# A change to a kernel

A Trainium2 kernel in raw Bass. Each change is traced through the code before it is run; then its result is given, and at the end why.

## The inputs

From the reference program:

~~~python
D_MODEL = 1024
BATCH = 1
SEQ = 512
DEPTH = 2
CHUNK = 64
Q_BLOCK = 128
N_A_LAYERS = DEPTH // 2
N_B_LAYERS = DEPTH - N_A_LAYERS
CONV_WIDTH = 31
D_FF = 4 * D_MODEL
N_HEADS = 8
QK_NOPE_DIM = 128
QK_ROPE_DIM = 64
QK_HEAD_DIM = QK_NOPE_DIM + QK_ROPE_DIM
V_HEAD_DIM = 128
Q_LORA_RANK = 384
KV_LORA_RANK = 256
ROPE_BASE = 10000.0
RMS_EPS = 1e-6
LN_EPS = 1e-5
DEPTH_2 = 1
DN_HEADS = 4
DN_HEAD_DIM = 128
DN_WIDTH = DN_HEADS * DN_HEAD_DIM
DN_QKV_WIDTH = 3 * DN_WIDTH
DN_CONV = 4
DN_CHUNK = 64
SWA_HEADS = 8
SWA_KV_HEADS = 2
SWA_HEAD_DIM = 64
SWA_GROUP = SWA_HEADS // SWA_KV_HEADS
SWA_WIDTH = SWA_HEADS * SWA_HEAD_DIM
SWA_KV_WIDTH = SWA_KV_HEADS * SWA_HEAD_DIM
WINDOW = 128
SWA_BLOCK = 128
REL_BUCKETS = 32
REL_MAX_DIST = 128
N_BRANCHES = 2
D_FF_2 = ((8 * D_MODEL // 3 + 255) // 256) * 256
D_IN = DN_QKV_WIDTH + DN_WIDTH + 2 * DN_HEADS + SWA_WIDTH + 2 * SWA_KV_WIDTH + N_BRANCHES * D_MODEL
EPS = 1e-6
_drawn_inputs = setup_inputs
def setup_inputs(seed=0):
    out = dict(first_inputs(seed))
    for name, value in second_inputs(seed + 1).items():
        if name != "x":
            out[name + "_2"] = value
    return out
def setup_inputs(seed=0):
    import zlib
    import numpy as np
    out = dict(_drawn_inputs(seed))
    spreads = {}
    factors = {'conv_b_pw1': 2.763,
     'conv_ln_b': 2.687,
     'mla_q_norm_g': 3.72,
     'attn_norm_2': 8.0,
     'dn_out_norm_2': 8.0,
     'swa_q_norm_2': 8.0,
     'swa_k_norm_2': 8.0,
     'swa_sinks_2': 200.0,
     'rel_bias_2': 23.291,
     'ffn_norm_2': 7.877}
    for name, (base, spread) in spreads.items():
        noise = np.random.default_rng([zlib.crc32(name.encode()), seed]).standard_normal(out[name].shape)
        drawn = base * np.exp(spread * noise) if base else spread * noise
        out[name] = __import__('jax').numpy.asarray(drawn.astype(out[name].dtype))
    for name, factor in factors.items():
        out[name] = (out[name] * factor).astype(out[name].dtype)
    return out
~~~

## The kernel

This version passes the check below. Parts that the changes do not touch are left out, as marked.

~~~python
import math
from contextlib import ExitStack
import concourse.bass as bass
from concourse import mybir
from concourse.alu_op_type import AluOpType as ALU
F32 = mybir.dt.float32
F32R = mybir.dt.float32r
ACT = mybir.ActivationFunctionType
AX_X = mybir.AxisListType.X
P = 128
SEQ = 512
TT = SEQ // P
D = 1024
DT = D // P
D_FF = 4096
FF_BLOCKS = D_FF // D
TAPS = 31
PAD = TAPS - 1
PE_TAPS, POOL_TAPS = 4, 7
DVE_TAPS = TAPS - PE_TAPS - POOL_TAPS
LAST_TAPS = 4
HALF_CHAIN = DVE_TAPS // 4
# ... lines 23 to 36 left out
for _name, _n in (("ident", P), ("ident_more", P // 2), ("ones", P), ("half_ones", P), ("inv_mask", 6 * P),
# ... lines 38 to 70 left out
STAGES = ([("mix0_pre", 8, 8), ("ln", 8, 8), ("kv", 2, 2), ("q", 3, 3), ("attn2", 0, 8)]
# ... lines 72 to 75 left out
STAGE_NO, SQUARES0, READS0, SQUARES, STAT_BANKS, ROOTS_BEFORE, READS_BEFORE = {}, {}, {}, {}, {}, {}, {}
_a = _b = 0
_last = {}
for _i, (_name, _n, _r) in enumerate(STAGES):
    STAGE_NO[_name], SQUARES0[_name], READS0[_name], SQUARES[_name] = _i, _a, _b, _n
# ... lines 81 to 88 left out
for _name, _n in (("mix0_pre", 8), ("ln", 8), ("kv", 2), ("q", 3), ("heads", 8), ("attn2", 8), ("swa", 4), ("dn", 4)):
# ... lines 90 to 100 left out
def build(nc, A, out):
    ctx = ExitStack()
    with ctx:
        def sb(name, shape, dt=F32):
            return ctx.enter_context(nc.sbuf_tensor(name, shape, dt))
        def sem(name):
            return ctx.enter_context(nc.semaphore(name))
# ... lines 108 to 111 left out
        xh = sb("xh", [P, DT, SEQ], F32R)
        xl = sb("xl", [P, DT, SEQ], F32R)
        hh = sb("hh", [P, DT, SEQ], F32R)
        hl = sb("hl", [P, DT, SEQ], F32R)
        Y = sb("Y", [P, DT, SEQ])
        Z = sb("Z", [P, 16, SEQ])
        E = sb("E", [P, 6, SEQ])
        SQ = sb("SQ", [P, 2, SEQ])
        NT = sb("NT", [P, 2, SEQ])
        RS = sb("RS", [P, SEQ])
        K = sb("K", [P, N_CONST])
# ... lines 123 to 129 stand in the diff
            return K[:, a:b]
        def cols(name):
            a, b = COLS[name]
            return small[:, a:b]
        def col(name, i):
            return small[:, COLS[name][0] + i:COLS[name][0] + i + 1]
        ident, ones, half_ones = map(const, ("ident", "ones", "half_ones"))
        def vec(name, i=0):
            return PV[:, VEC[name] + i:VEC[name] + i + 1]
        eps_rms, eps_ln = small[:, 0:1], small[:, 1:2]
# ... lines 140 to 143 left out
        pool_sum, TAP_BANK, ODD_BANK = (E[:, 0, :], E[:, 1, :]), (6, 7), (4, 5)
        product = [E[:, 2 + i % 4, :] for i in range(POOL_TAPS)]
# ... lines 146 to 154 left out
        UNIT_SCORE, UNIT_TURN, UNIT_OUT = (5, 4), 6, 7
        dn_square = (E[:, 5, :], RS[:, :])
# ... lines 157 to 201 left out
        def bcast_heads(m):
            return m.unsqueeze(1).to_broadcast([P, DN_H, P])
        raw_loaded = [sem("raw_loaded_even"), sem("raw_loaded_odd")]
        hi_ready, lo_ready, chunk_done = sem("hi_ready"), sem("lo_ready"), sem("chunk_done")
        pair_free = [sem("pair_free_even"), sem("pair_free_odd")]
        ones_loaded, vecs_loaded, onehot_loaded = sem("ones_loaded"), sem("vecs_loaded"), sem("onehot_loaded")
        consts_loaded, x_loaded = sem("consts_loaded"), [sem(f"x_loaded_{i}") for i in range(DT // 2)]
        eps_ready, pads_zeroed, y_zeroed = sem("eps_ready"), sem("pads_zeroed"), sem("y_zeroed")
        dve_step, act_step = sem("dve_step"), sem("act_step")
        post_sq, post_added, evac_half, half_done, post_summed, post_root, scaled, resid_half = map(
            sem, ("post_sq", "post_added", "evac_half", "half_done", "post_summed", "post_root", "scaled",
                  "resid_half"))
        pre_hi, pre_lo, q_hi, q_lo, pre_sq, pre_added, pre_summed, pre_root = map(
            sem, ("pre_hi", "pre_lo", "q_hi", "q_lo", "pre_sq", "pre_added", "pre_summed", "pre_root"))
        squares_ready, squares_summed = sem("squares_ready"), sem("squares_summed")
        root_ready, root_read = sem("root_ready"), sem("root_read")
        split_hi, split_done = sem("split_hi"), sem("split_done")
        first_hi, first_lo, squares_added = sem("first_hi"), sem("first_lo"), sem("squares_added")
# ... lines 220 to 228 stand in the diff
        rel_summed, rel_copied, rel_stored, bias_loaded, rel_ones = map(
            sem, ("rel_summed", "rel_copied", "rel_stored", "bias_loaded", "rel_ones"))
        rotated, roped = sem("rotated"), sem("roped")
        scores_ready, max_ready, probs_ready, probs_scaled, probs_turned, probs_back, pv_done = map(
            sem, ("scores_ready", "max_ready", "probs_ready", "probs_scaled", "probs_turned", "probs_back",
                  "pv_done"))
        slot_done, slot_free, z_free, dn_sq, dn_summed, dn_root, dn_normed = map(
            sem, ("slot_done", "slot_free", "z_free", "dn_sq", "dn_summed", "dn_root", "dn_normed"))
        ba_ready, softplus_in, softplus_out, decay_ready, decay_summed, decay_exps, beta_exp_ready = map(
            sem, ("ba_ready", "softplus_in", "softplus_out", "decay_ready", "decay_summed", "decay_exps",
                  "beta_exp_ready"))
        dn_taps_done, dn_silu_ready = sem("dn_taps_done"), sem("dn_silu_ready")
        spread_ready, rows_summed, products_ready, tokens_turned = map(
            sem, ("spread_ready", "rows_summed", "products_ready", "tokens_turned"))
        row_exp_ready, diffs_ready, decays_ready, a_ready, qk_ready, qe_ready, tok_ready = map(
            sem, ("row_exp_ready", "diffs_ready", "decays_ready", "a_ready", "qk_ready", "qe_ready", "tok_ready"))
        a_turned, at_ready, level_p, level_m, level_qr, level_t, wu_ready, wu_copied = map(
            sem, ("a_turned", "at_ready", "level_p", "level_m", "level_qr", "level_t", "wu_ready", "wu_copied"))
        ws_ready, new_ready, sum_ready, o_ready, o_copied, state_ready, out_scaled, out_turned = map(
            sem, ("ws_ready", "new_ready", "sum_ready", "o_ready", "o_copied", "state_ready", "out_scaled", "out_turned"))
        merged_hi, gate_scaled, hidden_raw = map(sem, ("merged_hi", "gate_scaled", "hidden_raw"))
        z_ready = sem("z_ready")
        gated_ready, merged_ready, side_gate, side_clamped, side_gated, branch_stored, branch_loaded = map(
            sem, ("gated_ready", "merged_ready", "side_gate", "side_clamped", "side_gated", "branch_stored",
# ... lines 253 to 271 left out
        def post_gain(i):
            name, at = (("mix_post", 0), ("ffn_post", 0), ("mix_post", DT), ("ffn_post", DT))[i]
            return lambda j: vec(name, at + j)
# ... lines 275 to 281 left out
        def rs_pair(tok=slice(0, SEQ)):
            return RS[:, tok].unsqueeze(1).to_broadcast([P, 2, tok.stop - tok.start])
# ... lines 284 to 298 left out
        def _(sp):
            def load(c, h=0):
                p, w = c % 2, WIDTH[c]
                if c >= 2:
                    sp.wait_ge(lo_ready, h * 2 + (c - 1))
# ... lines 304 to 308 left out
            n = CONST_COLS["ones"][1]
# ... lines 310 to 320 left out
            for c, n in runs(2, N_CHUNK, (START["pw2"] + 2, START["ffn_0"] + 4, START["ffn_1"] + 4)
                              + tuple(range(START["side"] + 4, START["side"] + 13))):
                if START["side"] + 4 <= c < START["side"] + 12:
                    j = c - START["side"] - 4
                    emptied(sp, START["side"] + j)
                    sp.dma_start(branch_scratch.ap()[j], RS[:, :]).then_inc(branch_stored, 16)
# ... lines 327 to 333 left out
                if c == START["pw2"] + 2:
                    sp.wait_ge(conv_ready, DT)
                    sp.dma_start(onehot, A["onehot"]).then_inc(onehot_loaded, 16)
                if c == START["ffn_0"] + 4:
                    sp.wait_ge(rel_copied, 1)
                    sp.dma_start(rel_scratch.ap(), rel_rows.unsqueeze(1).to_broadcast(
# ... lines 340 to 360 left out
        def _(pool):
            def rest(c, h=0):
                p, w = c % 2, WIDTH[c]
                pool.wait_ge(hi_ready, h * 2 + (c + 1))
                if c >= 2:
                    pool.wait_ge(chunk_done, h * 2 + (c - 1))
                pool.tensor_tensor(wlo[:, p, 0:w], wraw[:, p, 0:w], whi[:, p, 0:w],
                                   ALU.subtract).then_inc(lo_ready, 1)
            def add_products(j, h=0):
                for i in range(1, POOL_TAPS):
                    pool.wait_ge(products_scaled, h * (2 * POOL_TAPS) + (j * POOL_TAPS + i + 1))
                    if i > 1:
# ... lines 373 to 380 stand in the diff
                for j in range(2):
                    rest(2 + j, h)
                    add_products(j, h)
            def shift(j):
                pool.wait_ge(conv_ready, j + 1)
                pool.tensor_tensor(Y[:, j, :], Y[:, j, :], RS[:, :], ALU.subtract).then_inc(tile_shifted, 1)
            rest(DT)
            add_products(DT - 2)
            pool.wait_ge(shift_ready, 1)
# ... lines 390 to 398 stand in the diff
                if n > 3:
                    with pool.Fori(0, n // 2) as h:
                        rest(c, h)
                        rest(c + 1, h)
                    if n % 2:
                        rest(c + n - 1)
                else:
                    for k in range(n):
                        rest(c + k)
        @block.scalar
        def _(act):
            steps = [0]
            def step(ins):
                steps[0] += 1
                ins.then_inc(act_step, 1)
                act.wait_ge(act_step, steps[0])
            def head(c, h=0):
                if isinstance(h, int) and c + 2 * h >= N_CHUNK:
                    return
                p = c % 2
                w = WIDTH[c + 2 * h] if isinstance(h, int) else CW
                act.wait_ge(raw_loaded[p], h * 16 + 16 * (c // 2 + 1))
                if c >= 2:
                    act.wait_ge(chunk_done, h * 2 + (c - 1))
                act.activation(whi[:, p, 0:w], wraw[:, p, 0:w], ACT.Copy).then_inc(hi_ready, 1)
            def square(stage, src, j=0):
                at = SQUARES0[stage] + j
                if at >= 2:
                    act.wait_ge(squares_summed, at - 1)
                act.activation(SQ[:, at % 2, :], src, ACT.Square).then_inc(squares_ready, 1)
            def root(stage, n_feat, eps):
                sums, rt = STAT_BANKS[stage]
                act.wait_ge(squares_summed, SQUARES0[stage] + SQUARES[stage])
                if READS_BEFORE[stage]:
                    act.wait_ge(root_read, READS_BEFORE[stage])
                step(act.activation(ps[:, rt, :], ps[:, sums, :], ACT.Ln, scale=1.0 / n_feat, bias=eps))
# ... lines 435 to 440 left out
            def split_heads(name, dst, n=8, j0=0):
                for j in range(j0, j0 + n):
                    act.wait_ge(root_read, READS0[name] + j + 1)
                    act.activation(dst(j), NT[:, (SPLIT0[name] + j) % 2, :], ACT.Copy).then_inc(split_hi, 1)
            def root_table():
                act.preload_act_table_set("natural_log_exp_and_others")
            def boundary(i):
# ... lines 448 to 456 left out
                def post_root_of(half):
                    act.wait_ge(post_summed, 2 * i + half + 1)
                    step(act.activation(POST[half], POST[half], ACT.Ln, scale=1.0 / D, bias=eps_rms))
                    act.activation(POST[half], POST[half], ACT.Exp, scale=-0.5).then_inc(post_root, 1)
                def high(s, j, half):
                    (name, at, hi, _), hi_sem, _, _ = pre_norms(i)[s]
                    act.wait_ge(resid_half, DT * i + DT // 2 * half + j // 2 + 1)
                    act.activation(hi[:, j, TOK[half]], resid[:, j, TOK[half]], ACT.Copy,
                                   scale=vec(name, at + j)).then_inc(hi_sem, 1)
# ... lines 466 to 470 left out
                for m in range(2):
                    c = last - 3 + m
                    head(c + 2)
# ... lines 474 to 478 left out
                    if m == 0 and i == MIX0:
                        act.wait_ge(rel_summed, 1)
                        act.activation(rel_rows, ps[0:SW_H, 6, 0:RELW], ACT.Copy).then_inc(rel_copied, 1)
# ... lines 482 to 485 left out
                head(last + 1)
# ... lines 487 to 489 left out
                head(last + 2)
# ... lines 491 to 500 left out
                if i == FFN0:
                    for j in range(DT):
                        high(1, j, 1)
                    head(last + 3)
                pre_squares(1)
            def pre_root_of(i):
                act.wait_ge(pre_summed, i + 1)
                sums = ps[:, PRE_SUMS[i], :]
                step(act.activation(sums, sums, ACT.Ln, scale=1.0 / D, bias=eps_rms))
                act.activation(RS[:, :], sums, ACT.Exp, scale=-0.5).then_inc(pre_root, 1)
                if i == FFN1:
                    act.activation(ps[:, ROOT, :], sums, ACT.Exp, scale=-0.5).then_inc(root_ready, 1)
# ... lines 513 to 518 left out
            def first_weights(c, half):
# ... lines 520 to 522 left out
                return act.activation(whi[:, c, w], wraw[:, c, w], ACT.Copy)
            first_weights(0, 0).then_inc(first_hi, 1)
            root("mix0_pre", D, eps_rms)
# ... lines 526 to 535 left out
            def tap_weights(j, h=0):
                if not isinstance(h, int) or j + 2 * h >= 2:
                    act.wait_ge(pe_taps_done, h * 2 + (j - 1))
                for k in range(PE_TAPS):
                    ins = act.activation(diag[j % 2][k], ident, ACT.Copy, scale=tap(k, j, h))
# ... lines 541 to 547 left out
            def conv_products(j, h=0):
                gated(act, j, h)
                for i in range(POOL_TAPS):
                    if i >= 4:
                        act.wait_ge(products_added, h * (2 * POOL_TAPS - 2) +
                                    (j * (POOL_TAPS - 1) + max(1, i - 4)))
                    elif i == 0 and not (isinstance(h, int) and j == 0):
                        act.wait_ge(products_added, h * (2 * POOL_TAPS - 2) + j * (POOL_TAPS - 1))
                    src = shifted(PE_TAPS + i, j, h)
                    act.activation(product[i].unsqueeze(1), src.unsqueeze(1) if isinstance(h, int) else src, ACT.Copy,
                                   scale=tap(PE_TAPS + i, j, h)).then_inc(products_scaled, 1)
            tap_weights(0)
            tap_weights(1)
# ... lines 561 to 568 stand in the diff
            with act.Fori(1, DT // 2 - 1) as h:
                for j in range(2):
                    tap_weights(j, h)
                    sigmoid(j, h)
                    head(c0 + j + 2, h)
                    conv_products(j, h)
            for j in range(2):
# ... lines 576 to 582 stand in the diff
                conv_products(j, DT // 2 - 1)
            root_table()
            for j in range(DT):
# ... lines 586 to 595 stand in the diff
            base = SPLIT0["ln"]
            for j in range(DT):
                act.wait_ge(root_read, READS0["ln"] + j + 1)
                if j >= 2:
                    act.wait_ge(split_done, base + j - 1)
                step(act.activation(NT[:, (base + j) % 2, :], Y[:, j, :], ACT.Silu,
                                    scale=vec("ln_g", j), bias=vec("ln_b", j)))
                act.activation(hh[:, j, :], NT[:, (base + j) % 2, :], ACT.Copy).then_inc(split_hi, 1)
            root_table()
            c0 = START["pw2"]
            boundary(MIX0)
            def ffn(layer):
                c0 = START[f"ffn_{layer}"]
                def block_of(b, n=8):
                    for j in range(n):
# ... lines 611 to 619 left out
                        if not (isinstance(b, int) and b == 0 and j == 0):
                            head(c + 2, b * 4)
                head(c0 + 2)
# ... lines 623 to 629 left out
            def copy_pair(c, dst):
                multiplied(act, c)
                act.activation(dst, ps[:, pair(c):pair(c) + 2, :], ACT.Copy).then_inc(pair_free[c % 2], 1)
# ... lines 633 to 637 left out
            head(c0 + 3)
# ... lines 639 to 642 left out
            head(c0 + 4)
# ... lines 644 to 647 left out
            head(c + 2)
            square("q", E[:, 5, :], 2)
            copy_pair(c + 1, Z[:, 2:4, :])
            head(c + 3)
            root("q", Q_LORA, eps_rms)
            split_heads("q", lambda j: xh[:, 2 + j, :], 1)
            head(c + 4)
# ... lines 655 to 657 left out
            head(c + 5)
            for m in range(6):
                copy_pair(START["uq"] + m, (SQ[:, :, :], rope_raw)[m] if m < 2 else Y[:, 2 * m - 4:2 * m - 2, :])
                head(START["uq"] + m + 2)
            act.wait_ge(roped, 5)
            for m in range(4):
                c = START["uv"] + m
                multiplied(act, c)
                act.activation(V[:, :, m * 256:(m + 1) * 256],
                               ps[:, pair(c):pair(c) + 2, :].rearrange("p b (t n) -> p (b t) n", n=256),
                               ACT.Copy).then_inc(pair_free[c % 2], 1)
                if m < 2:
                    head(c + 2)
            head(START["wo"])
            head(START["wo"] + 1)
            def attend(n_keys, scale, group, dst):
                def back(it):
# ... lines 675 to 678 left out
                    act.activation(SQ[:, it % 2, 0:nk], ps[:, TURN[it % 2], 0:nk], ACT.Copy).then_inc(probs_back, 1)
                def output(g):
                    act.wait_ge(pv_done, group * (g + 1))
                    act.activation(dst(g), ps[:, OUTPUT[g % 2], :], ACT.Copy).then_inc(split_hi, 1)
# ... lines 683 to 697 left out
            head(START["sq"] + 1)
# ... lines 699 to 704 left out
            head(START["sv_ba"])
# ... lines 706 to 710 left out
            head(START["qkv"])
# ... lines 712 to 719 left out
            act.activation(sv_tok.rearrange("p (b t n) -> p b t n", t=2, n=P), sv_ba[:, :, :, 0:P],
                           ACT.Copy).then_inc(pair_free[c % 2], 1)
            def beta_and_softplus():
                step(act.activation(cols("beta"), cols("beta"), ACT.Exp, scale=-1.0))
                step(act.activation(cols("beta"), cols("beta"), ACT.Ln, bias=1.0))
                act.activation(cols("beta"), cols("beta"), ACT.Exp, scale=-1.0).then_inc(ba_ready, 1)
                step(act.activation(cols("soft"), cols("dt_in"), ACT.Abs))
                step(act.activation(cols("soft"), cols("soft"), ACT.Exp, scale=-1.0))
                act.activation(soft_sum, cols("soft"), ACT.Ln, bias=1.0)
                act.activation(cols("a_exp"), cols("a_log"), ACT.Exp).then_inc(softplus_out, 1)
            def decays():
                act.wait_ge(decay_summed, 1)
                act.activation(cols("cum"), ps[:, STAT, 0:16], ACT.Copy)
                act.activation(cols("rev_exp"), ps[:, STAT, 16:32], ACT.Exp)
                act.activation(cum_exp, ps[:, STAT, 0:16], ACT.Exp).then_inc(decay_exps, 1)
            def unit_exps(u):
# ... lines 736 to 739 left out
                for h in range(2):
                    at = ps[:, UNIT_SCORE[u % 2], h * 2 * P:h * 2 * P + unit_keys(u)]
                    ins = act.activation(at, at, ACT.Exp, bias=unit_col("neg_max", u, h),
                                         accum_out=unit_col("row_sum", u, h))
                ins.then_inc(probs_ready, 1)
            def unit_back(u):
# ... lines 746 to 748 left out
                act.activation(unit_halves(SQ[:, u % 2, :], u), unit_halves(ps[:, UNIT_TURN, :], u),
                               ACT.Copy).then_inc(probs_back, 1)
            def unit_output(j):
                act.wait_ge(pv_done, UNIT0 + 4 * (j + 1))
                act.activation(hh[:, 4 + j, :], ps[:, UNIT_OUT, :], ACT.Copy).then_inc(split_hi, 1)
            def z_copy(s):
# ... lines 755 to 759 left out
                act.activation(Z[:, s, :], ps[:, slot_bank(s), :], ACT.Copy).then_inc(
# ... lines 761 to 804 left out
            def copy_out(n):
                r = other_rows(n)
                act.wait_ge(o_ready, n + 1)
                act.activation(out_tile(n // 2)[r], by_head(ps[r, WS, :]), ACT.Copy).then_inc(o_copied, 1)
# ... lines 809 to 821 left out
            def side_sigmoid(j):
# ... lines 823 to 825 left out
                act.activation(RS[:, :], RS[:, :], ACT.Exp, scale=-1.0).then_inc(side_gated, 1)
            for t in range(TT):
# ... lines 828 to 846 left out
                act.activation(a_turn, ps[:, A_TURN, :], ACT.Copy).then_inc(at_ready, 1)
# ... lines 848 to 856 left out
                act.activation(vb_u(t), by_head(ps[:, U_BANK, :]), ACT.Copy).then_inc(wu_copied, 1)
# ... lines 858 to 869 left out
            for i in range(DN_H):
                act.wait_ge(gated_ready, i + 1)
                act.activation(hh[:, 4 + i, :], ps[:, OUT_TURN + i, :], ACT.Copy).then_inc(split_hi, 1)
# ... lines 873 to 875 left out
            for m in range(4):
# ... lines 877 to 881 left out
                act.activation(xh[:, 2 * m:2 * m + 2, :], ps[:, pair(c):pair(c) + 2, :], ACT.Copy).then_inc(merged_hi, 1)
# ... lines 883 to 885 left out
            def out_boundary():
                last = LAST[OUT]
                (name, at, hi, _), hi_sem, _, _ = pre_norms(OUT)[0]
# ... lines 889 to 893 left out
                def high(j, half):
                    added(j // 2, half)
                    act.activation(hi[:, j, TOK[half]], resid[:, j, TOK[half]], ACT.Copy,
                                   scale=vec(name, at + j)).then_inc(hi_sem, 1)
# ... lines 898 to 918 left out
            head(START["ffn_2"] + 2)
            pre_root_of(OUT)
            for c0, n, k0 in gated_blocks():
                for j in range(n):
# ... lines 923 to 926 left out
                    if c > START["ffn_2"]:
                        head(c + 2)
                    act.wait_ge(hidden_raw, k0 + j + 1)
                    act.activation(in_form(c, hh[:, j, :]), value, ACT.Copy).then_inc(hidden_hi, 1)
                for j in range(n, n + 4):
                    multiplied(act, c0 + j)
                    head(c0 + j + 2)
        @block.vector
        def _(dve):
            steps = [0]
            def step(ins):
                steps[0] += 1
                ins.then_inc(dve_step, 1)
                dve.wait_ge(dve_step, steps[0])
            def take_root(stage):
                dve.wait_ge(root_ready, STAGE_NO[stage] + 1)
            def norm_split(name, src, gain, hi, lo, n=8, between=None):
# ... lines 944 to 947 left out
                def rest(j):
                    dve.wait_ge(split_hi, base + j + 1)
                    dve.tensor_tensor(lo(j), NT[:, (base + j) % 2, :], hi(j), ALU.subtract).then_inc(split_done, 1)
                for j in range(n):
# ... lines 952 to 955 left out
                    dve.scalar_tensor_tensor(out=NT[:, (base + j) % 2, :], in0=src(j), scalar=gain(j),
                                             in1=ps[:, ROOT, :], op0=ALU.mult, op1=ALU.mult).then_inc(root_read, 1)
                    if j:
                        rest(j - 1)
                rest(n - 1)
            def weights_low(c):
                p, w = c % 2, WIDTH[c]
                dve.wait_ge(hi_ready, c + 1)
                dve.wait_ge(lo_ready, c)
                multiplied(dve, c - 2)
                dve.tensor_tensor(wlo[:, p, 0:w], wraw[:, p, 0:w], whi[:, p, 0:w], ALU.subtract).then_inc(lo_ready, 1)
            def boundary(i, full, evacuate):
# ... lines 968 to 982 left out
                def low(s, j, half):
                    (name, at, hi, lo), hi_sem, lo_sem, base = pre_norms(i)[s]
                    dve.wait_ge(hi_sem, base + DT * half + j + 1)
                    dve.scalar_tensor_tensor(out=lo[:, j, TOK[half]], in0=resid[:, j, TOK[half]], scalar=vec(name, at + j),
                                             in1=hi[:, j, TOK[half]], op0=ALU.mult,
                                             op1=ALU.subtract).then_inc(lo_sem, 1)
                for m in range(2):
# ... lines 990 to 995 left out
                    if m:
                        step(ins)
# ... lines 998 to 1002 left out
                for n in range(2):
                    ins = dve.tensor_tensor(presum[:, TOK[0]], presum[:, TOK[0]], sq_half[:, n, :], ALU.add)
                    if n == 0:
                        step(ins)
# ... lines 1007 to 1050 left out
                for half in range(2):
                    dve.wait_ge(pre_sq, DT * i + DT // 2 * (half + 1))
                    for n in (4, 2, 1):
                        ins = dve.tensor_tensor(Z[:, 0:n, TOK[half]], Z[:, 0:n, TOK[half]], Z[:, n:2 * n, TOK[half]],
                                                ALU.add)
                        if n > 1:
                            step(ins)
# ... lines 1058 to 1066 left out
            for m in range(1, DT // 2):
                dve.wait_ge(squares_ready, 2 * m + 2)
                step(dve.tensor_tensor(Y[:, 0:2, :], Y[:, 0:2, :], Y[:, 2 * m:2 * m + 2, :], ALU.add))
            dve.tensor_tensor(Y[:, 0, :], Y[:, 0, :], Y[:, 1, :], ALU.add).then_inc(squares_added, 1)
            def first_weights_low(c, w, ready, done):
                ready()
                dve.tensor_tensor(wlo[:, c, w], wraw[:, c, w], whi[:, c, w], ALU.subtract).then_inc(done, 1)
            def between_splits(j):
                if j == 0:
                    first_weights_low(0, slice(0, CW // 2), lambda: dve.wait_ge(first_hi, 1), first_lo)
                if j == 3:
                    first_weights_low(0, slice(CW // 2, CW), lambda: dve.wait_ge(hi_ready, 1), lo_ready)
            norm_split("mix0_pre", lambda j: resid[:, j, :], lambda j: vec("mix_pre", j),
                       lambda j: xh[:, j, :], lambda j: xl[:, j, :], between=between_splits)
            first_weights_low(1, slice(0, CW), lambda: dve.wait_ge(hi_ready, 2), lo_ready)
            def gate(j, h=0):
                dve.wait_ge(gate_ready, h * 2 + (j + 1))
                at = j % 2
                if isinstance(h, int):
                    dst, bias_ = U[:, 2 * h + j:2 * h + j + 1, PAD:UW], vec("b_pw1", 2 * h + j)
                else:
# ... lines 1088 to 1094 stand in the diff
                k = TAPS - taps + (2 * m + chain if taps == DVE_TAPS else even * chain + m)
                x = shifted(k, j, h)
                if isinstance(h, int):
                    x = x.unsqueeze(1)
                was = acc
                if m:
# ... lines 1101 to 1106 stand in the diff
                last = chain and m == taps - even - 1
                dve.scalar_tensor_tensor(out=NT[:, at:at + 1, :] if last else acc, in0=x, scalar=tap(k, j, h), in1=was,
                                         op0=ALU.mult, op1=ALU.add).then_inc(taps_done, 1)
            def tile_sum(j, h, done):
                at = j % 2
                dve.wait_ge(taps_done, done)
                t = 2 * h + j if isinstance(h, int) else h * 2 + j
                summed = Y[:, t:t + 1, :] if isinstance(h, int) else Y[:, bass.ds(t, 1), :]
                b_dw = vec("b_dw", t) if isinstance(h, int) else PV[:, bass.ds(h * 2 + (VEC["b_dw"] + j), 1)]
                dve.scalar_tensor_tensor(out=summed, in0=ps[:, TAP_BANK[at]:TAP_BANK[at] + 1, :],
                                         in1=NT[:, at:at + 1, :], op0=ALU.add, op1=ALU.add,
                                         scalar=b_dw).then_inc(conv_ready, 1)
            def end_and_begin(j, h, n):
                for m in range(HALF_CHAIN):
                    tap_add(j - 1, h, 1, HALF_CHAIN + m, n + (2 * m - 1))
                    tap_add(j, h, 0, m, n + 2 * m)
                tile_sum(j - 1, h, n + (2 * HALF_CHAIN - 1))
            def middle(j, h, n, first, last):
                for m in range(first, last):
                    tap_add(j, h, 1, m, n + (2 * m - 1))
                    tap_add(j, h, 0, HALF_CHAIN + m, n + 2 * m)
            gate(0)
            evens = 2 * HALF_CHAIN - 1
            for m in range(evens):
                tap_add(0, 0, 0, m, m)
            gate(1)
            for m in range(HALF_CHAIN):
                tap_add(0, 0, 1, m, evens + m)
            tap_add(0, 0, 0, evens, evens)
            begun = 3 * HALF_CHAIN
            with dve.Fori(0, DT // 2 - 1) as h:
                for j in range(1, 3):
                    n = h * (2 * DVE_TAPS) + (begun + (j - 1) * DVE_TAPS)
                    end_and_begin(j, h, n)
                    middle(j, h, n + 2 * HALF_CHAIN, 0, 1)
                    gate(j + 1, h)
                    middle(j, h, n + 2 * HALF_CHAIN, 1, HALF_CHAIN)
            j, h, left = 1, DT // 2 - 1, DVE_TAPS - LAST_TAPS
            n = begun + (DT - 2) * DVE_TAPS
            for m in range(HALF_CHAIN):
                tap_add(0, h, 1, HALF_CHAIN + m, n + 2 * m - 1)
                tap_add(1, h, 0, m, n + 2 * m, left)
# ... lines 1149 to 1186 stand in the diff
                                      ALU.subtract).then_inc(split_done, 1)
            def out_of(m, half, c):
                return Y[:, 2 * m:2 * m + 2, TOK[half]], half_bank(c, half)
            def mix_boundary(i):
                def full(m):
                    c = LAST[i] - 3 + m
                    if i == MIX0:
                        for n in range(2):
                            ins = dve.tensor_scalar(Y[:, 2 * m + n, :], ps[:, pair(c) + n, :], vec("b_pw2", 2 * m + n),
                                                    None, ALU.add)
# ... lines 1197 to 1208 left out
            def ffn(layer):
                c0 = START[f"ffn_{layer}"]
                def block_of(b, n=8):
                    for j in range(n):
# ... lines 1213 to 1215 left out
                        if j < 4:
# ... lines 1217 to 1227 left out
                            dve.tensor_tensor(hl[:, 2 * j:2 * j + 2, :], Z[:, 4 + 2 * p:6 + 2 * p, :],
                                              hh[:, 2 * j:2 * j + 2, :], ALU.subtract).then_inc(hidden_ready, 1)
# ... lines 1230 to 1254 left out
            def normed_pair(c, dst, bank=None):
                multiplied(dve, c)
                at = pair(c) if bank is None else bank
                dve.tensor_tensor(dst, ps[:, at:at + 2, :], rs_pair(), ALU.mult).then_inc(pair_free[c % 2], 1)
            dve.wait_ge(split_done, SPLIT0["ln"] + DT)
# ... lines 1260 to 1273 left out
            step(dve.memset(E[:, 4:6, :], 0.0))
            def rope(r, src, dsts):
                dve.wait_ge(rotated, r + 1)
                step(dve.tensor_tensor(NT[:, 0, :], ps[:, 6 + r % 2, :], sin_t, ALU.mult))
                step(dve.tensor_tensor(NT[:, 1, :], src, cos_t, ALU.mult))
                for n, (dst, p) in enumerate(dsts):
                    ins = dve.tensor_tensor(dst, NT[p, 0, :], NT[p, 1, :], ALU.add)
                    if n < len(dsts) - 1:
                        step(ins)
# ... lines 1283 to 1287 left out
            def attend(n_keys, group, name):
                def output(g):
                    dve.wait_ge(split_hi, SPLIT0[name] + g + 1)
                    dve.tensor_tensor(hl[:, g, :], ps[:, OUTPUT[g % 2], :], hh[:, g, :],
                                      ALU.subtract).then_inc(split_done, 1)
# ... lines 1293 to 1336 left out
            def all_tiles(name):
                return cols(name).unsqueeze(1).to_broadcast([P, TT, DN_H])
# ... lines 1339 to 1343 left out
            def key_norm(i):
# ... lines 1345 to 1348 left out
                step(dve.scalar_tensor_tensor(out=down[SW_D:P, :], in0=up[SW_D:P, :], scalar=vec("swa_k")[SW_D:P, :],
                                              in1=ps[SW_D:P, rt, :], op0=ALU.mult, op1=ALU.mult))
                step(dve.scalar_tensor_tensor(out=up[0:SW_D, :], in0=up[0:SW_D, :], scalar=vec("swa_k")[0:SW_D, :],
# ... lines 1352 to 1377 left out
            def unit_low(j):
                dve.wait_ge(split_hi, SPLIT0["swa"] + j + 1)
                dve.tensor_tensor(hl[:, 4 + j, :], ps[:, UNIT_OUT, :], hh[:, 4 + j, :],
                                  ALU.subtract).then_inc(split_done, 1)
# ... lines 1382 to 1450 left out
            def new_values(n):
                r = own_rows(n)
                dve.wait_ge(ws_ready, n + 1)
                dve.tensor_tensor(by_head(v_new[r, :]), vb_u(n // 2)[r], by_head(ps[r, WS, :]),
                                  ALU.subtract).then_inc(new_ready, 1)
# ... lines 1456 to 1469 left out
            def clamp_gate(j):
# ... lines 1471 to 1473 left out
                dve.tensor_scalar(RS[:, :], ps[:, SIDE_GATE, :], -80.0, None, ALU.max).then_inc(side_clamped, 1)
            def branch_term(j):
# ... lines 1476 to 1478 left out
                dve.tensor_tensor(RS[:, :], ps[:, SIDE_TERM, :], RS[:, :], ALU.mult).then_inc(pair_free[c % 2], 1)
            for t in range(TT):
# ... lines 1481 to 1516 left out
                dve.tensor_tensor(Y[:, 6:8, HALF:SEQ].rearrange("p g (h n) -> p g h n", n=P),
                                  ident.unsqueeze(1).unsqueeze(1).to_broadcast([P, 2, 2, P]),
                                  turn_mask.rearrange("p (g h n) -> p g h n", g=2, n=P), ALU.subtract).then_inc(level_t, 2)
# ... lines 1520 to 1522 left out
                for lv in range(1, 6):
# ... lines 1524 to 1531 left out
                    for g in range(2):
                        dve.wait_ge(level_qr, 10 * t + 2 * lv + g - 1)
                        part = slice(0 if lv < 5 else HALF, SEQ)
                        dve.tensor_tensor(inverse[g][:, part], inverse[g][:, part], ps[:, LEVEL_QR[g], part],
                                          ALU.subtract).then_inc(level_t, 1)
# ... lines 1537 to 1547 left out
            def gated_rest(i):
                dve.wait_ge(split_hi, SPLIT0["dn"] + i + 1)
                dve.tensor_tensor(hl[:, 4 + i, :], ps[:, OUT_TURN + i, :], hh[:, 4 + i, :],
                                  ALU.subtract).then_inc(split_done, 1)
# ... lines 1552 to 1560 left out
            for m in range(4):
# ... lines 1562 to 1569 left out
                dve.tensor_tensor(xl[:, 2 * m:2 * m + 2, :], term, xh[:, 2 * m:2 * m + 2, :],
                                  ALU.subtract).then_inc(pair_free[p], 1)
# ... lines 1572 to 1575 left out
            def out_boundary():
                last = LAST[OUT]
                (name, at, hi, lo), hi_sem, lo_sem, base = pre_norms(OUT)[0]
# ... lines 1579 to 1587 left out
                def low(j, half):
                    dve.wait_ge(hi_sem, base + DT * half + j + 1)
                    dve.scalar_tensor_tensor(out=lo[:, j, TOK[half]], in0=resid[:, j, TOK[half]], scalar=vec(name, at + j),
                                             in1=hi[:, j, TOK[half]], op0=ALU.mult,
                                             op1=ALU.subtract).then_inc(lo_sem, 1)
# ... lines 1593 to 1605 left out
                for half in range(2):
                    dve.wait_ge(pre_sq, DT * OUT + 4 + 2 * half)
                    for n in (4, 2, 1):
                        ins = dve.tensor_tensor(Z[:, 0:n, TOK[half]], Z[:, 0:n, TOK[half]], Z[:, n:2 * n, TOK[half]],
                                                ALU.add)
                        if n > 1:
                            step(ins)
# ... lines 1613 to 1615 left out
            for c0, n, k0 in gated_blocks():
                for j in range(n):
                    c = c0 + j
                    gate, value = gate_and_value(c)
                    root, scaled_value = in_form(c, RS[:, :]), in_form(c, Z[:, 2 + c % 2, :])
# ... lines 1621 to 1626 left out
                    dve.tensor_tensor(in_form(c, hl[:, j, :]), value, in_form(c, hh[:, j, :]),
                                      ALU.subtract).then_inc(pair_free[c % 2], 1)
# ... lines 1629 to 1631 left out
        def _(pe):
            def stats(stage, weights=ones, tiles=None):
                n, base = SQUARES[stage], SQUARES0[stage]
# ... lines 1635 to 1637 left out
                for j in tiles:
                    pe.wait_ge(squares_ready, base + j + 1)
                    pe.matmul(ps[:, STAT_BANKS[stage][0], :], weights, SQ[:, (base + j) % 2, :], start=j == 0,
                              stop=j == n - 1).then_inc(squares_summed, 1)
            def start_chunk(c, h=0):
                pe.wait_ge(lo_ready, h * 2 + (c + 1))
# ... lines 1644 to 1671 left out
            def project_half(c, half, hi, lo, need=None, second=None, second_need=None, midway=None):
# ... lines 1673 to 1692 left out
                elif c in LAST or c + 1 in LAST:
                    ins.then_inc(half_done, 1)
            def post_sums(i, half, parts):
                for s in parts:
# ... lines 1697 to 1700 left out
                    ins = pe.matmul(POST[half], ones, presum[:, TOK[half]] if s == 0 else sq_half[:, s - 1, :],
# ... lines 1702 to 1704 left out
            def boundary(i, hi, lo):
# ... lines 1706 to 1716 left out
                def pre_sums():
                    pe.wait_ge(pre_added, 2 * i + 2)
                    pe.matmul(ps[:, PRE_SUMS[i], :], ones, Z[:, 0, :], start=True, stop=True).then_inc(pre_summed, 1)
# ... lines 1720 to 1745 left out
            pe.matmul(ps[:, SUMS, :], ones, Y[:, 0, :], start=True, stop=True).then_inc(squares_summed, DT)
            c0 = START["pw1"]
            ready = operand("mix0_pre")
            def first_need(k):
                if k == 0:
                    pe.wait_ge(first_lo, 1)
                if k == DT // 2:
                    pe.wait_ge(lo_ready, 1)
                ready(k)
            project(c0, xh, xl, need=first_need, start=False)
            def taps(j, h=0, more=0):
                at = j % 2
                pe.wait_ge(diag_ready, h * 2 + (j + 1))
                gated(pe, j, h)
                if 2 * h + j >= 2:
                    pe.wait_ge(conv_ready, 2 * h + j - 1)
                weights = [(k, diag[at][k]) for k in range(PE_TAPS)]
                weights += [(PE_TAPS + POOL_TAPS + i, last_diag[i]) for i in range(more)]
                for n, (k, w) in enumerate(weights):
                    ins = pe.matmul(ps[:, TAP_BANK[at], :], w, shifted(k, j, h), start=n == 0,
# ... lines 1766 to 1775 stand in the diff
            taps(1, DT // 2 - 1, LAST_TAPS)
            pe.wait_ge(pair_free[1], DT // 2)
            def rest_sum(j):
# ... lines 1779 to 1785 stand in the diff
                pe.wait_ge(squares_ready, at + 1)
                pe.matmul(ps[:, SUMS, :], ones, SQ[:, at % 2, :], start=j == 0, stop=j == DT - 1).then_inc(squares_summed, 1)
            for j in range(DT - 2):
                rest_sum(j)
            pe.wait_ge(conv_ready, DT - 1)
            for j in range(DT - 2):
                rest_square(j)
            rest_sum(DT - 2)
            rest_square(DT - 2)
            rest_sum(DT - 1).then_inc(rest_summed, 1)
            rest_square(DT - 1)
            c0 = START["pw2"]
            project(c0, hh, hl, need=operand("ln"))
# ... lines 1799 to 1822 left out
            pe.wait_ge(lo_ready, c + 3)
# ... lines 1824 to 1907 left out
            def unit_turn(u):
# ... lines 1909 to 1911 left out
                for h in range(2):
                    for b in range(unit_keys(u) // P):
                        at = slice((2 * h + b) * P, (2 * h + b + 1) * P)
                        ins = pe.transpose(ps[:, UNIT_TURN, at], NT[:, u % 2, at], ident)
# ... lines 1916 to 1928 left out
            def dn_stat(i):
# ... lines 1930 to 1934 left out
                pe.matmul(ps[:, STAT, :], ones, dn_square[i % 2], start=True, stop=True).then_inc(dn_summed, 1)
# ... lines 1936 to 1951 left out
            def slot(s, hooks):
                c, n = slot_chunk(s), s % 2
                if n == 0:
                    pe.wait_ge(lo_ready, c + 1)
                was = s - 3
# ... lines 1957 to 1960 left out
                if 3 <= s < SLOTS - 1:
                    if was % 2:
                        emptied(pe, slot_chunk(was))
                    else:
                        pe.wait_ge(slot_free, was // 2 + 1)
# ... lines 1966 to 2012 left out
            def side(n):
                for i in range(side_at[0], side_at[0] + n):
                    j, r = i // 36, i % 36
                    c, p = START["side"] + j, (START["side"] + j) % 2
                    if r < 24:
                        if r == 0:
                            pe.wait_ge(lo_ready, c + 1)
# ... lines 2020 to 2163 left out
            def pre_sums():
                pe.wait_ge(pre_added, 2 * OUT + 2)
                pe.matmul(ps[:, PRE_SUMS[OUT], :], ones, Z[:, 0, :], start=True, stop=True).then_inc(pre_summed, 1)
# ... lines 2167 to 2298 left out
~~~

## The check

Each version is built for the chip and then run in the instruction-level simulator with its race detector on. The run must end, and the outputs must be finite and agree with the reference within bounds. A version can fail by a data race, a semaphore race, a deadlock, NaN or inf, wrong values, a read of memory that it has not written, or a refusal by the build. The simulator fills memory that was never written with NaN and refuses most reads of bytes that still belong to an earlier tile.

## Change 1, to the kernel above

~~~diff
--- before.py
+++ after.py
@@ -123,7 +123,7 @@
         PV = sb("PV", [P, N_VEC])
         small = sb("small", [P, N_COLS])
         ps = ctx.enter_context(nc.psum_tensor("ps", [P, 8, SEQ], F32))
-        SUMS, ROOT, SHIFT, REST_MEAN, SHIFT_TILES = 4, 5, 0, 3, 2
+        SUMS, ROOT, SHIFT, REST_MEAN = 4, 5, 0, 3
         SCORE, TURN, OUTPUT = (4, 5, 0, 1), (6, 2), (7, 3)
         def const(name):
             a, b = CONST_COLS[name]
@@ -220,9 +220,10 @@
         gate_ready, taps_done, conv_ready = sem("gate_ready"), sem("taps_done"), sem("conv_ready")
         diag_ready, pe_taps_done, products_scaled, products_added = map(
             sem, ("diag_ready", "pe_taps_done", "products_scaled", "products_added"))
-        shift_summed, shift_ready, tile_shifted, last_shifted, rest_summed, rest_squared, var_ready, centred = map(
-            sem, ("shift_summed", "shift_ready", "tile_shifted", "last_shifted", "rest_summed", "rest_squared", "var_ready",
+        shift_summed, shift_ready, tile_shifted, products_shifted, rest_summed, rest_squared, var_ready, centred = map(
+            sem, ("shift_summed", "shift_ready", "tile_shifted", "products_shifted", "rest_summed", "rest_squared", "var_ready",
                   "centred"))
+        mean_ready, rest_centred = sem("mean_ready"), sem("rest_centred")
         hidden_sq, hidden_hi, hidden_ready = map(sem, ("hidden_sq", "hidden_hi", "hidden_ready"))
         out_stored = sem("out_stored")
         tables_loaded, rows_loaded = sem("tables_loaded"), sem("rows_loaded")
@@ -373,8 +374,8 @@
                         pool.wait_ge(products_added, h * (2 * POOL_TAPS - 2) + (j * (POOL_TAPS - 1) + i - 1))
                     pool.tensor_tensor(pool_sum[j % 2], product[0] if i == 1 else pool_sum[j % 2], product[i],
                                        ALU.add).then_inc(products_added, 1)
+            rest(2)
             add_products(0)
-            rest(2)
             rest(3)
             add_products(1)
             with pool.Fori(1, DT // 2 - 1) as h:
@@ -390,9 +391,14 @@
             for j in range(3):
                 shift(j)
             add_products(DT - 1)
+            pool.wait_ge(products_added, DT * (POOL_TAPS - 1))
+            pool.tensor_tensor(pool_sum[1], pool_sum[1], RS[:, :], ALU.subtract).then_inc(products_shifted, 1)
             for j in range(3, DT - 1):
                 shift(j)
             rest(DT + 1)
+            pool.wait_ge(mean_ready, 1)
+            for j in range(DT // 2, DT):
+                pool.tensor_tensor(Y[:, j, :], Y[:, j, :], RS[:, :], ALU.subtract).then_inc(rest_centred, 1)
             for c, n in runs(DT + 2, N_CHUNK, [c + i for c in LAST for i in (0, 3)] + [START["uq"] + 1]):
                 if c in BY_DVE:
                     continue
@@ -561,8 +567,8 @@
             for i in range(LAST_TAPS):
                 act.activation(last_diag[i], ident, ACT.Copy, scale=tap(PE_TAPS + POOL_TAPS + i, 1, DT // 2 - 1))
             sigmoid(0)
+            head(c0 + 2)
             conv_products(0)
-            head(c0 + 2)
             sigmoid(1)
             head(c0 + 3)
             conv_products(1)
@@ -576,7 +582,7 @@
                 tap_weights(j, DT // 2 - 1)
                 if j:
                     act.wait_ge(shift_summed, 1)
-                    step(act.activation(ps[:, SHIFT, :], ps[:, SHIFT, :], ACT.Copy, scale=1.0 / (SHIFT_TILES * P)))
+                    step(act.activation(ps[:, SHIFT, :], ps[:, SHIFT, :], ACT.Copy, scale=1.0 / P))
                     act.activation(RS[:, :], ps[:, SHIFT, :], ACT.Copy).then_inc(shift_ready, 1)
                 sigmoid(j, DT // 2 - 1)
                 head(c0 + j + DT)
@@ -586,10 +592,11 @@
                 if j < DT - 1:
                     act.wait_ge(tile_shifted, j + 1)
                 else:
-                    act.wait_ge(last_shifted, 1)
+                    act.wait_ge(conv_ready, DT)
                 square("ln", Y[:, j, :], j)
             act.wait_ge(rest_summed, 1)
             act.activation(NT[:, 0, :], ps[:, REST_MEAN, :], ACT.Square, scale=1.0 / D).then_inc(rest_squared, 1)
+            act.activation(RS[:, :], ps[:, REST_MEAN, :], ACT.Copy, scale=1.0 / D).then_inc(mean_ready, 1)
             act.wait_ge(var_ready, 1)
             step(act.activation(ps[:, ROOT, :], ps[:, SUMS, :], ACT.Ln, bias=eps_ln))
             act.activation(ps[:, ROOT, :], ps[:, ROOT, :], ACT.Exp, scale=-0.5).then_inc(root_ready, 1)
@@ -1088,7 +1095,7 @@
                     dst, bias_ = U[:, bass.ds(h * 2 + j, 1), PAD:UW], PV[:, bass.ds(h * 2 + (VEC["b_pw1"] + j), 1)]
                 dve.scalar_tensor_tensor(out=dst, in0=ps[:, 2 * at:2 * at + 1, :], scalar=bias_,
                                          in1=SQ[:, at:at + 1, :], op0=ALU.add, op1=ALU.mult).then_inc(pair_free[at], 1)
-            def tap_add(j, h, chain, m, done, taps=DVE_TAPS):
+            def tap_add(j, h, chain, m, done, taps=DVE_TAPS, shifted_sum=False):
                 at = j % 2
                 acc = ps[:, (TAP_BANK, ODD_BANK)[chain][at]:(TAP_BANK, ODD_BANK)[chain][at] + 1, :]
                 even = DVE_TAPS // 2
@@ -1101,6 +1108,9 @@
                     dve.wait_ge(taps_done, done)
                 elif chain == 0:
                     dve.wait_ge(pe_taps_done, h * 2 + (j + 1))
+                elif shifted_sum:
+                    dve.wait_ge(products_shifted, 1)
+                    was = pool_sum[at].unsqueeze(1)
                 else:
                     dve.wait_ge(products_added, h * (2 * POOL_TAPS - 2) + (j + 1) * (POOL_TAPS - 1))
                     was = pool_sum[at].unsqueeze(1)
@@ -1149,38 +1159,33 @@
             n += 2 * HALF_CHAIN
             tile_sum(0, h, n - 1)
             for m in range(HALF_CHAIN):
-                tap_add(1, h, 1, m, n + 2 * m - 1, left)
+                tap_add(1, h, 1, m, n + 2 * m - 1, left, True)
                 tap_add(1, h, 0, HALF_CHAIN + m, n + 2 * m, left)
             n += 2 * HALF_CHAIN
             for m in range(HALF_CHAIN, left - DVE_TAPS // 2):
                 tap_add(1, h, 1, m, n - (m == HALF_CHAIN), left)
                 n += 1
             tile_sum(1, h, n)
-            dve.wait_ge(shift_ready, 1)
-            dve.wait_ge(conv_ready, DT)
-            dve.tensor_tensor(Y[:, DT - 1, :], Y[:, DT - 1, :], ps[:, SHIFT, :], ALU.subtract).then_inc(last_shifted, 1)
             def centre(j):
-                if j == DT - 1:
-                    dve.wait_ge(last_shifted, 1)
-                else:
-                    dve.wait_ge(tile_shifted, j + 1)
-                dve.wait_ge(squares_summed, SQUARES0["ln"] + j + 1)
                 dve.scalar_tensor_tensor(out=Y[:, j, :], in0=ps[:, REST_MEAN, :], scalar=-1.0 / D, in1=Y[:, j, :],
                                          op0=ALU.mult, op1=ALU.add).then_inc(centred, 1)
             dve.wait_ge(rest_squared, 1)
-            centre(0)
             dve.wait_ge(squares_summed, SQUARES0["ln"] + DT)
             dve.scalar_tensor_tensor(out=ps[:, SUMS, :], in0=ps[:, SUMS, :], scalar=1.0 / D, in1=NT[:, 0, :],
                                      op0=ALU.mult, op1=ALU.subtract).then_inc(var_ready, 1)
-            for j in range(1, 5):
+            dve.wait_ge(mean_ready, 1)
+            for j in range(DT // 2 - 1):
                 centre(j)
             take_root("ln")
             for j in range(DT + 1):
                 if j < DT:
-                    dve.wait_ge(centred, j + 1)
+                    if j < DT // 2:
+                        dve.wait_ge(centred, j + 1)
+                    else:
+                        dve.wait_ge(rest_centred, j - DT // 2 + 1)
                     dve.tensor_tensor(Y[:, j, :], Y[:, j, :], ps[:, ROOT, :], ALU.mult).then_inc(root_read, 1)
-                    if j + 5 < DT:
-                        centre(j + 5)
+                    if j == 0:
+                        centre(DT // 2 - 1)
                 if j >= 1:
                     dve.wait_ge(split_hi, SPLIT0["ln"] + j)
                     dve.tensor_tensor(hl[:, j - 1, :], NT[:, (SPLIT0["ln"] + j - 1) % 2, :], hh[:, j - 1, :],
@@ -1766,10 +1771,8 @@
                                     stop=n == len(weights) - 1)
                 ins.then_inc(pe_taps_done, 1)
             def shift_sums():
-                for j in range(SHIFT_TILES):
-                    pe.wait_ge(conv_ready, j + 1)
-                    ins = pe.matmul(ps[:, SHIFT, :], ones, Y[:, j, :], start=j == 0, stop=j == SHIFT_TILES - 1)
-                ins.then_inc(shift_summed, 1)
+                pe.wait_ge(conv_ready, 1)
+                pe.matmul(ps[:, SHIFT, :], ones, Y[:, 0, :], start=True, stop=True).then_inc(shift_summed, 1)
             for j in range(DT - 1):
                 project(c0 + 1 + j, xh, xl, hooks={(0, 4): lambda: taps(j % 2, j // 2),
                                                    (1, 2): shift_sums if j == DT - 2 else lambda: None})
@@ -1779,7 +1782,7 @@
                 if j < DT - 1:
                     pe.wait_ge(tile_shifted, j + 1)
                 else:
-                    pe.wait_ge(last_shifted, 1)
+                    pe.wait_ge(conv_ready, DT)
                 return pe.matmul(ps[:, REST_MEAN, :], ones, Y[:, j, :], start=j == 0, stop=j == DT - 1)
             def rest_square(j):
                 at = SQUARES0["ln"] + j
~~~

### Trace

1. Hunks in order.
 - SHIFT_TILES is dropped.
 - Semaphore last_shifted is replaced by products_shifted; mean_ready and rest_centred are new.
 - Pool: rest(2) moves ahead of add_products(0). After add_products(7), pool_sum[1] (E[:,1]) has RS subtracted. After rest(9), Y[4..7] have RS subtracted.
 - Scalar: head(c0+2) moves ahead of conv_products(0). The shift scale becomes 1/P. The square of Y[7] waits on conv_ready 8. RS receives REST_MEAN/D.
 - Vector: tap_add gains shifted_sum. The last_shifted operation goes. centre loses its waits and covers only j=0..3. The loop waits on centred or rest_centred.
 - PE: shift_sums uses Y[0] only, into bank 0. rest_sum(7) waits on conv_ready 8.

2. Is the new shift consistent? One matmul with ones over Y[:,0,:] sums 128 values per token, and `scale=1.0 / P` gives their mean. It is start=True, stop=True, with one increment, and act waits for shift_summed 1. Any shift common to all tiles cancels in layer norm, provided all eight tiles get it. Tiles 0..6 get it by shift(j). Tile 7 must get it through pool_sum[1].

3. Does tile 7 get it once? Pool waits products_added 48 = 8*6, which is the total add_products makes, then subtracts RS in place. RS was awaited with shift_ready 1. On vector, DVE_TAPS=20, left=16, HALF_CHAIN=5. The call `tap_add(1, h, 1, m, n + 2 * m - 1, left, True)` at m=0 takes the shifted_sum branch, waits products_shifted 1 and seeds the odd chain from pool_sum[1]. For m=1..4 the `if m` branch is taken. So Y[7] comes out shifted exactly once, and conv_ready 8 publishes it. Both readers of Y[7] wait on that.

4. Can that new wait close a cycle? products_shifted needs shift(0..2), hence conv_ready 3, and add_products(7), hence conv_products(1,3) on scalar. That needs shift_ready, hence shift_summed, hence conv_ready 1 and PE reaching chunk 7. None of these needs tile 7's odd chain. Shifts 3..6 come later and need conv_ready at most 7, which vector supplies from tile 6 before the seed. No cycle.

5. Is RS rewritten too early? Scalar writes RS after rest_summed. That follows rest_sum(6), which needs tile_shifted 7, so all seven shifts have read RS. It also follows conv_ready 8, which followed products_shifted. Ordered.

6. Does Pool's centring of Y[4..7] collide with readers? It waits mean_ready. PE's reads in rest_sum finish before rest_summed. The squares of tiles 0..6 were seen by PE before rest_sum(7). The square of Y[7] precedes the RS copy on scalar, whose queue the Trainium skill's PSUM page calls strict FIFO, so it ends before the copy's increment. Pool writes SBUF only, legal for it. Vector multiplies j=4..7 after rest_centred 1..4, matching four increments.

7. Vector's centre(0..2) follows squares_summed for all eight tiles, rest_squared and mean_ready, so Y's readers are done and scalar no longer reads bank 3. centre(3) is issued at j==0, before the j=3 wait for centred 4: counts 3+1=4. Bank 3 versus scalar's Ln on banks 4 and 5: different banks. SUMS in bank 4 is normalised only after PE's last square sum. pw2's chunk 8 needs every split, so a later write to bank 3 cannot overtake centre(3).

8. Now the swap at the start. Data first: head(2) and rest(2) both wait chunk_done 1, so whi[0] and wlo[0] are free. load(2) waits lo_ready 1, as before. For deadlock, head(2) needs only chunk 0 and its load, and neither needs conv_products(0). So buffers and progress are sound.

9. Who increments lo_ready early on? Vector makes the first two: the second half of chunk 0 in between_splits(3), then `first_weights_low(1, slice(0, CW), lambda: dve.wait_ge(hi_ready, 2), lo_ready)` after norm_split. Pool's rest(2) makes the third. The waits are by count: PE's start_chunk(1) wants lo_ready 2 and load(3) wants lo_ready 3-1=2. Both mean "chunk 1's low half is written". Is vector's second increment still ordered before Pool's?

10. In the old order, yes. Vector issues first_weights_low(1) before gate(0). conv_products(0) began with gated(act, 0). Pool's add_products(0) waits products_scaled, and rest(2) came after it. Likewise head(2) came after conv_products(0). Both links ran through gate(0), hence through vector's second increment.

11. In the new order, rest(2) waits hi_ready 3 and chunk_done 1 only. hi_ready 3 comes from head(2), now right after sigmoid(0), needing raw_loaded and chunk_done 1. Chunk 0 on PE needs first_lo, lo_ready 1 and the split tiles. The last split_done comes from rest(7) inside norm_split, one instruction before first_weights_low(1). load(2) needs lo_ready 1. None of these reaches vector's second increment. The bodies of sigmoid and multiplied are left out, but sigmoid(0) cannot wait on gate(0), because gate(0) waits on gate_ready.

12. Consequence: with vector delayed after rest(7), Pool can raise lo_ready from 1 to 2. start_chunk(1) would then read wlo[1] unwritten, and load(3) could overwrite wraw[1] still being read. In likely timing vector wins, since chunk 0's remaining low matmuls, the sigmoid, the copy and Pool's subtract all come after. The values may then be right, yet the wait for 2 can be met by different increments. weights_low, the later vector helper, carries `dve.wait_ge(lo_ready, c)` for just this order; rest has no such wait.

13. Does the loop afterwards share the weakness? From rest(2) to rest(9) all lo_ready increments are Pool's, in its own order. Only the vector-to-Pool handover at counts 2 and 3 is exposed.

14. Weighing: the layer norm rewrite closes in all its counts and lifetimes. The swap of rest(2) and head(2) removes the only visible chain between vector's second lo_ready increment and Pool's third. The forecast is a semaphore race on lo_ready, reported before the data consequences, with some doubt because sigmoid and the end of project are left out.

Verdict before the run: it fails with a semaphore race (chance of passing: 27 in 100).

### Result

The version failed with a semaphore race.

~~~text
SemaphoreRace: Pool (I-489) increments semaphore 103:lo_ready from 2 to 3 and is not ordered after SP (I-15991)'s wait for it >= 2, which can be met by DVE (I-3414) (incremented it to 2) and also by this update: on hardware the wait may pass after either.
~~~

## Trying a fix

Step 12 found this fault. Pool's I-489 is `rest(2)`, raising `lo_ready` from 2 to 3. SP's I-15991 is the wait for 2 in `load(3)`, and DVE's I-3414 is `first_weights_low(1, ...)`. Pool needs its own wait for 2 before `rest(2)`, which also covers `start_chunk(1)`.

~~~diff
--- before.py
+++ after.py
@@ -375,4 +375,5 @@
                     pool.tensor_tensor(pool_sum[j % 2], product[0] if i == 1 else pool_sum[j % 2], product[i],
                                        ALU.add).then_inc(products_added, 1)
+            pool.wait_ge(lo_ready, 2)
             rest(2)
             add_products(0)
~~~

Only two increments of `lo_ready`, both by DVE, precede `rest(2)`, so Pool's third is now ordered after the increments that any wait for 2 counts. DVE's second needs `hi_ready` 2 and the split, neither of which needs Pool, so no cycle is visible. All later increments up to `rest(9)` are Pool's own. The remaining risk is a second fault in the layer norm rewrite, whose counts and lifetimes appear to close. Chance of passing: 86 in 100.

The patched version passed the check.

The run confirms that the added wait removes the reported race and that no second fault shows; the patched version was not run on a chip. The patch cures the fault. It gives up the freedom of `rest(2)` to run before DVE has written `wlo[1]`; both moves of the swap stay. The same wait before `head(c0 + 2)` on the scalar engine should also do, since `rest(2)` waits for `hi_ready` 3 (not run). That SP's wait is the one in `load(3)` is likely, as the calls of `load` are left out.

## Why change 1 failed

The message rests on this rule: an increment that a wait did not count, but that could meet it in place of one that it counted, must be ordered after that wait, or after the increments that it counted.

Before the change, `rest(2)` stood behind `add_products(0)`, which waits on `products_scaled`. Its producer calls `gated(act, j, h)`; that body is left out and likely waits for `gate(0)`, which DVE issues after `first_weights_low(1, ...)`.

The Trainium skill's overview page says that engines run in parallel, ordered only by semaphores. A chip could therefore let `load(3)` overwrite `wraw[1]` while DVE reads it. This needs a late DVE (not run).

The trace in hindsight. The forecast was right. Steps 9 to 12 decided it, and they hold. Recounted: 3-1=2 for `load(3)`, 8*6=48 for `products_added`, 3+1=4 for `centred`. Step 10's "Both links ran through gate(0)" rests on the left-out `gated`, and step 11's claim about `sigmoid(0)` rests on that left-out body. Step 13 does not need `BY_DVE`: the printed Pool code calls `rest` for chunks 2 to 9 itself, and `BY_DVE` skips only chunks from `DT + 2`, which is 10. The result settles step 11 for this check: `sigmoid(0)` does not order the pair. For step 10, the original kernel's pass shows only that some chain ordered it there. The layer norm rewrite of steps 2 to 7 stands in the patched version, which passed.

To carry over. When a change moves an increment earlier on one engine's queue and another engine makes the preceding increments of that semaphore, find the chain of waits that puts it after them; if the moved-past call carried the only such chain, a wait for an earlier count is exposed unless the moved increment is ordered after that wait.
